# A change to a kernel

A Trainium2 kernel in raw Bass. Each change is traced through the code before it is run; then its result is given, and at the end why.

## The inputs

From the reference program:

~~~python
D_MODEL = 1024
BATCH = 1
SEQ = 512
DEPTH = 1
D_MIX = D_MODEL
ATT_WIDTH = D_MIX // 2
POOL_WIDTH = D_MIX - ATT_WIDTH
HEAD_DIM = 64
N_HEADS = ATT_WIDTH // HEAD_DIM
IDX_HEADS = 4
IDX_DIM = 64
IDX_ROPE_DIM = 32
INDEX_TOPK = 256
POOL_WINDOWS = (2, 4, 8, 16)
N_POOL_GROUPS = len(POOL_WINDOWS)
POOL_CH = POOL_WIDTH // N_POOL_GROUPS
D_FF = 2816
ROPE_THETA = 10000.0
NORM_EPS = 1e-6
Q_BLOCK = 128
IN_SPLITS = (ATT_WIDTH, ATT_WIDTH, ATT_WIDTH, IDX_HEADS * IDX_DIM, IDX_DIM, IDX_HEADS, POOL_WIDTH)
IN_COLS = sum(IN_SPLITS)
GRID_W = 64
CTX_LEN = 256
A_HEADS = 8
A_KV_HEADS = 2
A_GROUPS = A_HEADS // A_KV_HEADS
B_HEADS = 8
B_KV_HEADS = 2
B_GROUPS = B_HEADS // B_KV_HEADS
WINDOW = 128
BLOCK = 128
CONV_WIDTH = 3
LN_EPS = 1e-5
QK_EPS = 1e-6
N_MOD = 6
DEEPNORM_ALPHA = (2.0 * DEPTH) ** 0.25
DEEPNORM_BETA = (8.0 * DEPTH) ** -0.25
OFF_QA = 0
OFF_KA = OFF_QA + A_HEADS * HEAD_DIM
OFF_VA = OFF_KA + A_KV_HEADS * HEAD_DIM
OFF_QB = OFF_VA + A_KV_HEADS * HEAD_DIM
def setup_inputs(seed=0):
    out = dict(first_inputs(seed))
    for name, value in second_inputs(seed + 1).items():
        if name != "x":
            out[name + "_2"] = value
    return out
def setup_inputs(seed=0):
    import zlib
    import numpy as np
    out = dict(_drawn_inputs(seed))
    spreads = {}
    factors = {'ffn1_norm': 4.541,
     'mix_norm': 3.858,
     'q_norm': 8.0,
     'k_norm': 8.0,
     'ffn2_norm': 7.579,
     'ctx_2': 8.0,
     'c_ctx_2': 4.854,
     'b_mod_2': 6.121,
     'b_in_2': 8.0,
     'attn_sink_2': 8.0,
     'q_norm_g_2': 8.0,
     'k_norm_g_2': 8.0,
     'w_branch_a_2': 2.715,
     'w_branch_b_2': 3.194,
     'ln1_b_2': 2.873,
     'conv_b_2': 8.0,
     'ln2_b_2': 2.851}
    for name, (base, spread) in spreads.items():
        noise = np.random.default_rng([zlib.crc32(name.encode()), seed]).standard_normal(out[name].shape)
        drawn = base * np.exp(spread * noise) if base else spread * noise
        out[name] = jnp.asarray(drawn.astype(out[name].dtype))
    for name, factor in factors.items():
        out[name] = (out[name] * factor).astype(out[name].dtype)
    return out
~~~

## The kernel

This version passes the check below. Parts that the changes do not touch are left out, as marked.

~~~python
from contextlib import ExitStack
import numpy as np
import concourse.bass as bass
from concourse import mybir
F32 = mybir.dt.float32
F32R = mybir.dt.float32r
I32 = mybir.dt.int32
ALU = mybir.AluOpType
ACT = mybir.ActivationFunctionType
AX_X = mybir.AxisListType.X
P = 128
D = 1024
S = 512
KT = D // P
ST = S // P
# ... lines 16 to 20 left out
DH = 64
# ... lines 22 to 30 left out
RMS_EPS, QK_EPS, LN_EPS = 1e-6, 1e-6, 1e-5
# ... lines 32 to 39 left out
SLOTS = 4
# ... lines 41 to 53 left out
def constants():
# ... lines 55 to 62 left out
    before = np.where(col >= row, np.float32(0), neg)
    after = np.where(col <= row, np.float32(0), neg)
    zero = np.zeros((P, P), np.float32)
# ... lines 66 to 70 left out
        for where, half in parts:
# ... lines 72 to 84 left out
        self.engine, self.sem, self.n, self.links = engine, sem, 0, 0
    def link(self, instruction):
        instruction.then_inc(self.sem, 1)
        self.n, self.links = self.n + 1, self.links + 1
        self.engine.wait_ge(self.sem, self.n)
# ... lines 90 to 111 left out
def _build(nc, t, stack):
# ... lines 113 to 191 left out
    zero = sb("zero", 1)
# ... lines 193 to 195 left out
    rn = sb("rn", ST)
    small = sb("small", 4 * 64)
# ... lines 198 to 215 left out
    ssq = sb("ssq", 64)
# ... lines 217 to 220 left out
    exp_of_zero = sb("exp_of_zero", 1)
# ... lines 222 to 233 left out
    vec_rows = at("vec_rows", ("hid", ST * D), 4 * P)
# ... lines 235 to 238 left out
    ctx_nat = at("ctx_nat", ("kv", 0), CT * D)
# ... lines 240 to 276 left out
    sq2 = at("sq2", ("free", 4 * S), 2 * S)
    dev = at("dev", ("free", 10 * S), 2 * S)
    ln2_gB = at("ln2_gB", ("kv", 0), D)
    ln2_bB = at("ln2_bB", ("kv", D), D)
    out_nat = at("out_nat", ("free", 8 * S), ST * D)
    aff = at("aff", ("free", 8 * S), 2 * HS)
    ps = stack.enter_context(nc.psum_tensor("ps", [P, 8, 512], F32))
    def sem(name):
        return stack.enter_context(nc.semaphore(name))
# ... lines 286 to 289 left out
    raw_in = [sem(f"raw_in{j}") for j in range(SLOTS)]
# ... lines 291 to 294 left out
    slab_done = sem("slab_done")
    drained_v, drained_a = sem("drained_v"), sem("drained_a")
    v_step, a_step, p_step = sem("v_step"), sem("a_step"), sem("p_step")
# ... lines 298 to 320 left out
    exp_begun = sem("exp_begun")
# ... lines 322 to 326 left out
    low_zero = sem("low_zero")
    at_T, at_hi, at_lo = sem("at_T"), sem("at_hi"), sem("at_lo")
    gate_ready = sem("gate_ready")
    mean_sum, centred, scaled, shifted = sem("mean_sum"), sem("centred"), sem("scaled"), sem("shifted")
    normed_x, sq_added, act_low = sem("normed_x"), sem("sq_added"), sem("act_low")
# ... lines 332 to 337 stand in the diff
        for tile in range(ST):
            for head in range(NH):
                w = P * (tile + 1)
                yield dict(W=w,
                           products=[(0, [(qT1[:, ((tile % 2) * NH + head) * P:][:, 0:P],
# ... lines 343 to 346 left out
    def units2(q, kH, kL, v, out, banded):
        for tile in range(ST):
            for head in range(NH):
                kv = head // (NH // NKV)
                latents, context = [kv * (CTX + S) + CTX + n * P for n in range(-1, ST)], kv * (CTX + S)
                mask, col0 = zero[:, 0:1].broadcast_to([P, CTX + S]), 0
# ... lines 353 to 370 left out
    lower, upper = slice(0, DH), slice(DH, P)
# ... lines 372 to 383 left out
    ACT_BEFORE = {"f1": 0, "f2": 2 * KT, "f3": 5 * KT}
# ... lines 385 to 387 left out
    DVE_LOWS = 4
# ... lines 389 to 409 left out
    def tile(buf, n, w=S):
        return buf[:, bass.ds(n * w, w)]
    def bank(b, w=512, first=0):
        return ps[:, b, first:first + w]
# ... lines 414 to 431 left out
    def out_block(n):
        return out_nat[:, (n % ST) * D + (n // ST) * 512:][:, 0:512]
    block = stack.enter_context(nc.Block())
    def rotate(E, link, v, tmp, heads, groups, half, cos, sin, last=None):
# ... lines 436 to 465 left out
    def _(sp):
        for half in range(2):
# ... lines 468 to 482 left out
        for st in stages:
# ... lines 484 to 493 left out
            if st["name"] == "q":
                sp.wait_ge(mod_cols, 7)
                sp.wait_ge(slab_done, stage_of["idx"]["base"])
                sp.dma_start(pool_w[:].rearrange("c (g d) -> c g d", g=4),
                             t["pool_w"][0].rearrange("g c d -> c g d")).then_inc(misc_in, 16)
            if st["name"] == "f2_up2":
                sp.wait_ge(mod_cols, 12)
                sp.dma_start(bias2[:], t["b_in_2"][0:1, 0:1536].broadcast_to([P, 1536])).then_inc(bias_in, 16)
            if st["name"] == "f3_up1":
                sp.wait_ge(slab_done, stage_of["f3_up0"]["base"])
                sp.dma_start(ln2_gB[:], t["ln2_g_2"].broadcast_to([P, D])).then_inc(gb_in, 16)
                sp.dma_start(ln2_bB[:], t["ln2_b_2"].broadcast_to([P, D])).then_inc(gb_in, 16)
# ... lines 506 to 513 left out
    def _(pool):
# ... lines 515 to 530 left out
        link = chain.link
# ... lines 532 to 563 left out
        def normal_low(n):
# ... lines 565 to 567 left out
            G.tensor_tensor(half_of(actL, k, half), aff[:, (n % 2) * HS:][:, 0:HS], half_of(actH, k, half).bitcast(F32),
                            ALU.subtract).then_inc(act_low, 1)
        for st in stages:
# ... lines 571 to 585 left out
            else:
# ... lines 587 to 592 left out
                if st["name"] == "idx":
                    pool.wait_ge(slab_done, stage_of["ctxkv"]["base"])
                    pool.wait_ge(lo_ready, st["base"] * 2)
                    zero_halves(qiT, S, qi_zero)
                if st["name"] == "pool":
                    pool.wait_ge(slab_done, stage_of["idx"]["base"])
# ... lines 599 to 613 left out
    def _(pe):
# ... lines 615 to 630 left out
        def feature_tiles(name, opH, opL, ready, K=KT, drained=drained_v, after=None, late=None, peel=0, during=None, tail=None,
                          first=None, paired=False):
            st = stage_of[name]
            def body(i, js=range(SLOTS)):
                for j in js:
                    pe.wait_ge(lo_ready, (i * 4 + (st["base"] + j + 1)) * 2)
                    pe.wait_ge(drained, i * 4 + (drain_base[name] + j - 3))
                    for k in range(K):
                        if j == 0:
                            pe.wait_ge(ready[0], ready[1] + k + 1)
                        a = j * SLAB + k * P
                        mm = split_product(bank(j), wH[:, a:a + P], wL[:, a:a + P],
                                           opH[:, k * S:(k + 1) * S], opL[:, k * S:(k + 1) * S], k == 0, k == K - 1)
                        if during and (i, j, k) == (1, 0, 3):
                            during()
                        if tail and isinstance(i, int) and k < K - 1:
                            tail(j, k)
                    mm.then_inc(slab_done, 1)
                    if after and isinstance(i, int):
                        after(i, j)
                    if tail and isinstance(i, int):
                        tail(j, K - 1)
                    if late and j == 1 and not (isinstance(i, int) and i == 0):
                        late(i - 1)
            for i in range(peel):
                if i == 0 and first:
                    first()
                elif i == 0 and paired:
                    slab_pair(name, ready, K, after=after)
                    body(0, range(2, SLOTS))
# ... lines 661 to 665 left out
        def slab_pair(name, ready, K, after=None):
            st, d0 = stage_of[name], drain_base[name]
            for ks in (range(K - 1), (K - 1,)):
                for j in range(2):
                    for k in ks:
                        if k == 0:
                            pe.wait_ge(lo_ready, (st["base"] + j + 1) * 2)
                            pe.wait_ge(drained_v, d0 + j - 3)
                        if j == 0:
                            pe.wait_ge(ready[0], ready[1] + k + 1)
                        a = j * SLAB + k * P
                        mm = split_product(bank(j), wH[:, a:a + P], wL[:, a:a + P],
                                           hidH[:, k * S:(k + 1) * S], hidL[:, k * S:(k + 1) * S], k == 0, k == K - 1)
                        if k == K - 1:
                            mm.then_inc(slab_done, 1)
                            if after:
                                after(0, j)
        def token_tiles(name, width, bank0, before, after=None, tiles=None):
            st = stage_of[name]
            before()
            for j in range(SLOTS):
                pe.wait_ge(lo_ready, (st["base"] + j + 1) * 2)
                if tiles is not None:
                    pe.wait_ge(act_ready, tiles + 2 * j + 2)
# ... lines 690 to 697 left out
                mm.then_inc(slab_done, 1)
# ... lines 699 to 707 left out
        for k in range(KT):
            if k >= 4:
                pe.wait_ge(act_ready, k - 3)
            for q in range(ST):
                if k % 4 == 0:
                    pe.wait_ge(x_in[k // 4 * ST + q], 16)
                mm = nc.tensor.transpose(bank(2 + k % 4, P, q * P), xnat[:, q * D + k * P:q * D + (k + 1) * P], ident)
# ... lines 715 to 718 left out
        def first_slabs():
            for j, k0, k1, then in ((0, 0, 4, None), (1, 0, 4, vector_turns), (0, 4, 8, None), (1, 4, 8, None),
# ... lines 721 to 725 left out
                        pe.wait_ge(act_ready, k + 1)
                    a = j * SLAB + k * P
                    mm = split_product(bank(j), wH[:, a:a + P], wL[:, a:a + P],
                                       actH[:, k * S:(k + 1) * S], actL[:, k * S:(k + 1) * S], k == 0, k == KT - 1)
                if k1 == KT:
# ... lines 731 to 742 stand in the diff
            for j in range(2, SLOTS):
                pe.wait_ge(lo_ready, (st["base"] + j + 1) * 2)
                pe.wait_ge(drained_v, d0 + j - 3)
                for k in range(K):
                    a = j * SLAB + k * P
                    mm = split_product(bank(j), wH[:, a:a + P], wL[:, a:a + P],
                                       hidH[:, k * S:(k + 1) * S], hidL[:, k * S:(k + 1) * S], k == 0, k == K - 1)
                    early(j, k)
                mm.then_inc(slab_done, 1)
            for half in range(2):
                for j in range(SLOTS):
                    if half == 0:
                        pe.wait_ge(lo_ready, (st["base"] + 4 + j + 1) * 2)
                        pe.wait_ge(drained_v, d0 + j + 1)
                    else:
                        pe.wait_ge(half_drained, seen + j + 1)
                    for k in range(K):
# ... lines 760 to 781 stand in the diff
                for js in ((0, 1, 2), (3,)):
                    for k in range(KT):
                        for j in js:
                            if half == 0 and k == 0:
                                pe.wait_ge(lo_ready, (st["base"] + j + 1) * 2)
                                pe.wait_ge(drained_v, d0 + j - 3)
# ... lines 788 to 795 left out
                            if half == 1 and k == KT - 1:
                                mm.then_inc(slab_done, 1)
                        if (half, js, k) == (0, (0, 1, 2), 4):
                            moments(1)
                        if (half, js, k) == (0, (3,), 1):
                            spread_moments(1)
# ... lines 802 to 806 left out
        def up_down(name, hid0, first_hook, during=None):
            for n, (f0, nf) in enumerate(PARTS_OF[name]):
# ... lines 809 to 812 left out
                ready = (act_low, KT - DVE_LOWS) if name == "f3" else (act_ready, ACT_BEFORE[name])
                feature_tiles(f"{name}_up{n}", actH, actL, ready, after=hooked,
# ... lines 815 to 819 left out
                if name == "f1" and n < 2:
                    feature_tiles(f"f1_down{n}", hidH, hidL, (hid_ready, hid0 + f0), K=nf,
                                  after=ctx_sums(f"f1_down{n}"), peel=2, paired=True)
                    continue
                feature_tiles(f"{name}_down{n}", hidH, hidL, (hid_ready, hid0 + f0), K=nf,
# ... lines 825 to 840 left out
        def context_turn():
# ... lines 842 to 845 left out
            for k in range(KT):
                for q in range(CT):
                    mm = nc.tensor.transpose(bank(4 + k // 2, P, (k % 2) * CTX + q * P),
                                             ctx_nat[:, q * D + k * P:q * D + (k + 1) * P], ident)
# ... lines 850 to 860 left out
        for j in range(SLOTS):
# ... lines 862 to 874 left out
            mm.then_inc(slab_done, 1)
# ... lines 876 to 902 left out
        for j in range(SLOTS):
            pe.wait_ge(lo_ready, (st["base"] + j + 1) * 2)
            pe.wait_ge(drained_v, drain_base["ctxkv"] + j + 1)
            for k in range(KT):
# ... lines 907 to 909 left out
                if k == KT - 1:
                    mm.then_inc(slab_done, 1)
# ... lines 912 to 1033 left out
        def first_out1():
# ... lines 1035 to 1043 left out
            out1_part(0, range(4)).then_inc(slab_done, 1)
            pe.wait_ge(lo_ready, (base + 2) * 2)
            out1_part(1, range(4, KT))
            out1_part(1, range(4)).then_inc(slab_done, 1)
            out1_part(2, range(4)).then_inc(slab_done, 1)
            pe.wait_ge(lo_ready, (base + 4) * 2)
            out1_part(3, range(4, KT))
            out1_part(3, range(4)).then_inc(slab_done, 1)
# ... lines 1052 to 1055 left out
        token_tiles("proj0", 512, 4, before_proj0, tiles=3 * KT)
# ... lines 1057 to 1108 left out
        def merge(i):
            for j in range(SLOTS):
# ... lines 1111 to 1118 left out
                mm.then_inc(slab_done, 1)
# ... lines 1120 to 1129 left out
        def moments(half):
            pe.wait_ge(acc_done, ACC_TOTAL[2] + 4 * (half + 2))
            pe.wait_ge(sq_added, 4 * (half + 2))
            for q in (2 * half, 2 * half + 1):
                product(ps[:, 5, q:q + 1], acc[:, q * P:(q + 1) * P], ones[:, 0:1], True, True)
                mm = product(ps[:, 5, 4 + q:5 + q], sq[:, q * P:(q + 1) * P], ones[:, 0:1], True, True)
            mm.then_inc(row_sum, 1)
        def spread_moments(half):
            pe.wait_ge(rn_ready, 4 + half)
            for q in (2 * half, 2 * half + 1):
                product(bank(6, P, q * P), rn[:, q:q + 1].broadcast_to([P, P]), ident, True, True)
# ... lines 1141 to 1147 stand in the diff
        chain = Chain(act, a_step)
        link = chain.link
        act.dma_start(ident, t["const"][:, 0:P]).then_inc(const_in, 16)
        act.wait_ge(cleared, 1)
        act.dma_start(vec_rows[0:KT, 0:P], vec_sources[0][1].rearrange("(r c) -> r c", c=P)).then_inc(gain_in, 16)
# ... lines 1153 to 1159 left out
        def split(st, i, j):
# ... lines 1161 to 1164 left out
            if st["name"] != "f1_up0" or not isinstance(i, int):
                act.wait_ge(slab_done, i * 4 + (st["base"] + j - 3))
            for b in (a, a + w // 2):
                nc.scalar.activation(wH[:, b:b + w // 2], raw[:, b:b + w // 2], ACT.Copy).then_inc(hi_ready, 1)
        def slabs(name, per, drain, finish=None, unroll=False, last=None):
            st = stage_of[name]
            def body(i, then, k):
                for j in range(SLOTS):
# ... lines 1173 to 1188 left out
        nc.scalar.activation(gain0[:], bank(7, KT), ACT.Copy).then_inc(gain_ready, 1)
        act.wait_ge(gain_ready, 1)
        for k in range(KT):
            act.wait_ge(drained_v, k + 1)
            nc.scalar.activation(tile(actH, k), tile(x, k), ACT.Copy, scale=gain0[:, k:k + 1]).then_inc(act_hi, 1)
            if k in (1, 2, 4, 5):
                split(stage_of["f1_up0"], 0, (1, 2, 4, 5).index(k))
        for n in range(2 * ST):
# ... lines 1197 to 1199 left out
            nc.scalar.activation((sq, rB)[n % 2][:], xnat[:, q * D + half * 512:][:, 0:512], ACT.Square,
                                 accum_out=ssq[:, n:n + 1]).then_inc(sq_ready, 1)
        act.dma_start(const[:, P:], t["const"][:, P:]).then_inc(tables_in, 16)
        for dst, src in ((gain1[:, 0:DH], t["q_norm"]), (gain1[:, DH:], t["k_norm"]),
# ... lines 1204 to 1206 left out
            act.dma_start(dst, src.broadcast_to([P, src.shape[1]])).then_inc(misc_in, 16)
# ... lines 1208 to 1218 left out
        def silu(name):
            def drain(i, j):
# ... lines 1221 to 1223 left out
                else:
                    f = i * 2 + j // 2
                    act.wait_ge(h_ready, f + (SILU_BEFORE[name] + 1))
                    nc.scalar.activation(tile(hidH, f), h[:], ACT.Copy).then_inc(h_high, 1)
            return drain
        def normed(name, gain, acc0):
            def drain(i, j):
                m = i * 4 + j
                act.wait_ge(drained_v, i * 4 + (drain_base[name] + j + 1))
                nc.scalar.activation(tile(actH, m), tile(x, m), ACT.Copy, scale=col(gain, m)).then_inc(act_hi, 1)
                act.wait_ge(acc_done, i * 4 + (acc0 + j))
                nc.scalar.activation(sq[:], tile(x, m), ACT.Square).then_inc(sq_ready, 1)
# ... lines 1236 to 1250 left out
        def token_stage(name, bank0, into, width, wait=None, early=None, order=range(ST)):
# ... lines 1252 to 1254 left out
            act.wait_ge(slab_done, st["base"] + SLOTS)
# ... lines 1256 to 1258 left out
            for n, q in enumerate(order):
                if n == 2 and early:
                    early()
                nc.scalar.activation(into[:, q * width:(q + 1) * width], bank(bank0 + q, width), ACT.Copy,
                                     scale=rn[:, q:q + 1]).then_inc(drained_a, 1)
# ... lines 1264 to 1282 left out
        for j in range(SLOTS):
            if j == 3:
                relus(4, 12)
            act.wait_ge(slab_done, stage_of["pool"]["base"] + j + 1)
            nc.scalar.activation(tile(u_pool, j), bank(j), ACT.Copy).then_inc(drained_a, 1)
            split(stage_of["k"], 0, j)
            if j == 1:
                act.wait_ge(idx_T, 1)
                for half in (lower, upper):
                    nc.scalar.activation(kiT[half, :], ps[0:DH, 6, :], ACT.Copy).then_inc(idx_keys, 1)
# ... lines 1293 to 1297 left out
        def tile_columns(q):
# ... lines 1299 to 1301 left out
            for b, half in enumerate((lower, upper)):
                nc.scalar.activation(into[half, :, b, :], src[half], ACT.Copy).then_inc(qk_out, 1)
            act.wait_ge(qk_T, 2 * q + 2)
            nc.scalar.activation(kT1[:].rearrange("p (a s) -> p a s", a=4)[:, :, q * P:(q + 1) * P],
                                 bank(3).rearrange("p (a s) -> p a s", a=4), ACT.Copy).then_inc(qk_out, 1)
        def pool_high(g):
            act.wait_ge(pool_mm, g + 1)
            nc.scalar.activation(tile(hidH, 4 + g), bank(POOL_BANK[g]), ACT.Copy,
                                 scale=col("pool_scale", g)).then_inc(pool_hi, 1)
# ... lines 1311 to 1315 left out
        nc.scalar.activation(exp_of_zero[:], zero[:], ACT.Exp).then_inc(exp_begun, 1)
# ... lines 1317 to 1321 left out
        def attention(units, n0, probT, begin=None, during=None):
            def exps(n):
# ... lines 1324 to 1327 left out
                nc.scalar.activation(p, p, ACT.Exp, scale=-1.0, bias=stat[:, c:c + 1],
                                     accum_out=stat[:, 32 + c:33 + c]).then_inc(probs, 1)
            def copy(n):
# ... lines 1331 to 1334 left out
                nc.scalar.activation(probT[:, (n % 2) * 768:][:, 0:w], bank(4, w), ACT.Copy).then_inc(probT_a, 1)
# ... lines 1336 to 1352 left out
        for k in range(4):
            act.wait_ge(at_T, k + 1)
            nc.scalar.activation(tile(hidH, k), bank(AT1_BANK[k]), ACT.Copy).then_inc(at_hi, 1)
        load_mod(7)
        slabs("out1", 0, normed("out1", "ffn2_norm", ACC_TOTAL[1]))
        def modulated(i, j):
            m = i * 4 + j
            act.wait_ge(drained_v, i * 4 + (drain_base["f2_down2"] + j + 1))
            nc.scalar.activation(tile(actH, m), tile(x, m), ACT.Identity, scale=modc[:, bass.ds(m + 8, 1)],
                                 bias=modc[:, bass.ds(m, 1)]).then_inc(act_hi, 1)
# ... lines 1363 to 1367 left out
        def gate(i, j):
            act.wait_ge(slab_done, i * 4 + (stage_of["gates"]["base"] + j + 1))
            nc.scalar.activation(tile(gates, i * 4 + j), bank(j), ACT.Sigmoid,
                                 bias=col("b_gate", i * 4 + j)).then_inc(drained_a, 1)
        def turned_high(n):
            act.wait_ge(q2_T, max(n, 1) + 1)
            src, high, _, copy = turned(n)
            nc.scalar.activation(high, src, ACT.Copy).then_inc(q2_hi, 1)
            if copy is not None:
                nc.scalar.activation(copy, src, ACT.Copy).then_inc(k2_hi, 1)
        def last_gates(i):
# ... lines 1379 to 1387 left out
            nc.scalar.activation(exp_of_zero[:], zero[:], ACT.Exp).then_inc(exp_begun, 1)
            split(stage_of["merge"], 0, 2)
        def during2(n):
            u = n - len(group1)
            if u == 0:
                act.wait_ge(slab_done, stage_of["merge"]["base"])
                nc.scalar.activation(tile(gates, 15), bank(3), ACT.Identity, bias=col("b_gate", 15)).then_inc(drained_a, 1)
# ... lines 1395 to 1400 left out
        for k in range(KT):
            act.wait_ge(at_T, 4 + k + 1)
            nc.scalar.activation(tile(actH, k), bank(k), ACT.Copy).then_inc(at_hi, 1)
# ... lines 1404 to 1406 left out
        def square(e):
# ... lines 1408 to 1410 left out
            nc.scalar.activation(part(sq2, e), part(dev, e), ACT.Square).then_inc(sq_ready, 1)
        def affine(n):
# ... lines 1413 to 1418 left out
            for into, done in ((aff[:, (n % 2) * HS:][:, 0:HS], shifted), (half_of(actH, k, half), act_hi)):
                nc.scalar.activation(into, half_of(x, k, half), ACT.Identity, scale=ln_col[:, k:k + 1],
                                     bias=ln_col[:, KT + k:KT + k + 1]).then_inc(done, 1)
# ... lines 1422 to 1443 left out
        def conv(name, n0):
            def drain(i, j):
                chan = i * 2 + (PARTS3[n0][0] + j // 2 + (NF if j % 2 else 0))
                buf = (cg, cu)[j % 2][:, (j // 2) * S:(j // 2 + 1) * S]
                act.wait_ge(slab_done, i * 4 + (stage_of[name]["base"] + j + 1))
                act.wait_ge(hid_ready, i * 2 + (2 * (NF + KT) + PARTS3[n0][0] + j // 2 - 1))
                nc.scalar.activation(buf, bank(j), ACT.Identity, scale=col("conv_w1", chan),
                                     bias=col("conv_b", chan)).then_inc(conv_c, 1)
                if j % 2:
                    gbuf = cg[:, (j // 2) * S:(j // 2 + 1) * S]
                    act.wait_ge(drained_v, i * 4 + (drain_base[name] + j))
                    nc.scalar.activation(gbuf, gbuf, ACT.Silu).then_inc(silu_ready, 1)
            return drain
# ... lines 1457 to 1474 stand in the diff
        link = chain.link
        V = nc.vector
        def rsqrt(out, v, w, last=None, room=None):
            a, y = small[:, 64:64 + w], out if room is None else room
            link(V.tensor_scalar(y.bitcast(I32), v.bitcast(I32), 1, None, ALU.logical_shift_right))
            link(V.tensor_scalar(y.bitcast(I32), y.bitcast(I32), -1.0, RSQRT_MAGIC, ALU.mult, ALU.add))
            for step in range(3):
                link(V.tensor_tensor(a, v, y, ALU.mult))
                link(V.scalar_tensor_tensor(a, a, -0.5, y, ALU.mult, ALU.mult))
                ins = V.scalar_tensor_tensor(out if step == 2 else y, a, 1.5, y, ALU.add, ALU.mult)
                if step == 2 and last is not None:
                    ins.then_inc(last[0], 1)
                    dve.wait_ge(*last)
                else:
                    link(ins)
        def row_scale(n, eps):
            dve.wait_ge(row_sum, n)
            link(V.tensor_scalar(small[:, 0:ST], bank(4, ST), eps, None, ALU.add))
            row_root(n)
        def row_root(n):
            rsqrt(rn[:], small[:, 0:ST], ST, last=(rn_ready, n + 1), room=bank(4, ST, 64) if n else None)
# ... lines 1496 to 1505 left out
        for k in range(KT + 1):
# ... lines 1507 to 1509 left out
            if k:
                dve.wait_ge(act_hi, k)
                V.scalar_tensor_tensor(tile(actL, k - 1), bank(2 + (k - 1) % 4), gain0[:, k - 1:k],
                                       tile(actH, k - 1).bitcast(F32), ALU.mult, ALU.subtract).then_inc(act_ready, 1)
# ... lines 1514 to 1517 left out
        V.tensor_tensor(small[:, 0:ST], ssq[:, 0:ST], ssq[:, ST:2 * ST], ALU.add).then_inc(acc_done, KT)
        dve.wait_ge(acc_done, KT)
        link(V.tensor_scalar(small[:, 0:ST], small[:, 0:ST], 1.0 / D, RMS_EPS, ALU.mult, ALU.add))
# ... lines 1521 to 1544 left out
        def hidden(name, i, q, hid0):
            st, d0 = stage_of[name], drain_base[name]
            f = i * 2 + q
            dve.wait_ge(slab_done, i * 4 + (st["base"] + 2 * q + 1))
            V.tensor_tensor(g1[:], bank(2 * q), rB[:], ALU.mult).then_inc(drained_v, 1)
            dve.wait_ge(slab_done, i * 4 + (st["base"] + 2 * q + 2))
            V.tensor_tensor(ur[:], bank(2 * q + 1), rB[:], ALU.mult).then_inc(drained_v, 1)
            dve.wait_ge(drained_v, i * 4 + (d0 + 2 * q + 2))
# ... lines 1553 to 1555 left out
            V.tensor_tensor(tile(hidL, f), h[:], tile(hidH, f).bitcast(F32), ALU.subtract).then_inc(hid_ready, 1)
            dve.wait_ge(hid_ready, f + (hid0 + 1))
        def add_down(name):
            st, d0 = stage_of[name], drain_base[name]
            def body(i, hook=None):
                for j in range(SLOTS):
                    m = i * 4 + j
                    if hook:
                        hook(i, j)
                    dve.wait_ge(slab_done, i * 4 + (st["base"] + j + 1))
# ... lines 1566 to 1571 left out
            dve.wait_ge(drained_v, d0 + KT)
# ... lines 1573 to 1581 left out
        def last_down(name, scale, gain, act0, hi0, sq0, acc0):
            st, d0 = stage_of[name], drain_base[name]
            link(V.memset(acc[:], 0.0))
            def body(i):
                for j in range(SLOTS):
                    m = i * 4 + j
                    dve.wait_ge(slab_done, i * 4 + (st["base"] + j + 1))
                    V.scalar_tensor_tensor(tile(x, m), bank(j), scale, tile(x, m), ALU.mult, ALU.add).then_inc(drained_v, 1)
                    dve.wait_ge(drained_v, i * 4 + (d0 + j + 1))
                    dve.wait_ge(act_hi, i * 4 + (hi0 + j + 1))
                    V.scalar_tensor_tensor(tile(actL, m), tile(x, m), col(gain, m), tile(actH, m).bitcast(F32),
                                           ALU.mult, ALU.subtract).then_inc(act_ready, 1)
# ... lines 1594 to 1597 left out
        def context_operand():
            dve.wait_ge(ctx_T, 1)
            for k in range(KT):
# ... lines 1601 to 1605 left out
                V.tensor_tensor(lo, h[:, (k % 2) * CTX:][:, 0:CTX], hi.bitcast(F32), ALU.subtract).then_inc(hc_ready, 1)
# ... lines 1607 to 1644 left out
        for g, v in ((0, vA), (1, vB)):
            dve.wait_ge(slab_done, stage_of["ctxkv"]["base"] + 2 * g + 2)
# ... lines 1647 to 1743 left out
        def attention(units, n0, probT, during=None):
            def logits(n):
# ... lines 1746 to 1752 left out
                V.tensor_tensor_reduce(out=prob_of(n)[:, 0:u["W"]], in0=src, in1=u["mask"],
                                       scale=-(DH ** -0.5), scalar=start, op0=ALU.add, op1=ALU.min,
                                       accum_out=stat[:, c:c + 1]).then_inc(logit, 1)
# ... lines 1756 to 1816 left out
        st, d0 = stage_of["f2_down2"], drain_base["f2_down2"]
# ... lines 1818 to 1877 left out
        def merge(i):
            for j in range(SLOTS):
                m = i * 4 + j
                dve.wait_ge(slab_done, i * 4 + (stage_of["merge"]["base"] + j + 1))
# ... lines 1882 to 1886 left out
                V.tensor_tensor(tile(hidL, m), mA[:], tile(hidH, m).bitcast(F32), ALU.subtract).then_inc(hid_ready, 1)
                dve.wait_ge(hid_ready, i * 4 + (2 * NF + KT + j + 1))
        chain.loop(0, 2, 12, merge)
        def gated_tile(name, i, j, gate0):
            m = i * 4 + j
            dve.wait_ge(slab_done, i * 4 + (stage_of[name]["base"] + j + 1))
            V.scalar_tensor_tensor(tile(x, m), bank(j), modc[:, bass.ds(m + gate0, 1)], tile(x, m),
                                   ALU.mult, ALU.add).then_inc(drained_v, 1)
        def half_tile(name, half, j, gate0, seen):
            m = 4 + j
            xh = half_of(x, m, half)
            if half:
                dve.wait_ge(slab_done, stage_of[name]["base"] + m + 1)
            else:
                dve.wait_ge(half_done, seen + j + 1)
            V.scalar_tensor_tensor(xh, bank(j, HS, half * HS), modc[:, gate0 + m:gate0 + m + 1], xh,
                                   ALU.mult, ALU.add).then_inc(drained_v if half else half_drained, 1)
# ... lines 1904 to 1914 left out
        mu, c, md = (ln_mean[:, g * ST:(g + 1) * ST] for g in range(3))
        def centre(e):
# ... lines 1917 to 1919 left out
            V.tensor_tensor(part(dev, e), x[:, k * S + first:][:, 0:w], rB[:, first:first + w],
                            ALU.subtract).then_inc(centred, 1)
        def add_square(e):
            _, first, w = SQUARED[e]
            dve.wait_ge(sq_ready, base + e + 1)
            V.tensor_tensor(sq[:, first:first + w], sq[:, first:first + w], part(sq2, e), ALU.add).then_inc(sq_added, 1)
# ... lines 1926 to 1930 left out
        def second_tile(half, j):
# ... lines 1932 to 1934 left out
            else:
                dve.wait_ge(half_drained, j + 1)
# ... lines 1937 to 1940 left out
        def moments(half):
            two = slice(2 * half, 2 * half + 2)
            dve.wait_ge(row_sum, 3 + half)
            link(V.tensor_copy(mu[:, two], ps[:, 5, 2 * half:2 * half + 2]))
            again = bank(5, 2, 16)
            link(V.tensor_tensor(md[:, two], ps[:, 5, 2 * half:2 * half + 2], c[:, two], ALU.subtract))
            link(V.tensor_tensor(again, ps[:, 5, 2 * half:2 * half + 2], c[:, two], ALU.subtract))
            link(V.tensor_tensor(md[:, two], md[:, two], again, ALU.mult))
            link(V.scalar_tensor_tensor(small[:, two], ps[:, 5, 4 + 2 * half:6 + 2 * half], LN_EPS, md[:, two],
                                        ALU.add, ALU.subtract))
            rsqrt(rn[:, two], small[:, two], 2, last=(rn_ready, 4 + half), room=bank(5, 2, 20))
        def normal(n):
            half, k = n // KT, n % KT
            xh = half_of(x, k, half)
            link(V.tensor_tensor(xh, xh, bank(7, HS, half * HS), ALU.subtract))
            V.tensor_tensor(xh, xh, bank(6, HS, half * HS), ALU.mult).then_inc(normed_x, 1)
        def low(n):
# ... lines 1958 to 1960 left out
            V.tensor_tensor(half_of(actL, k, half), aff[:, (n % 2) * HS:][:, 0:HS], half_of(actH, k, half).bitcast(F32),
                            ALU.subtract).then_inc(act_ready, 1)
# ... lines 1963 to 1979 left out
        for j in range(SLOTS):
# ... lines 1981 to 1985 left out
        moments(0)
# ... lines 1987 to 2015 left out
        moments(1)
# ... lines 2017 to 2019 left out
        def conv(i, n):
# ... lines 2021 to 2023 left out
            for j in range(SLOTS):
# ... lines 2025 to 2031 left out
                if j % 2:
# ... lines 2033 to 2037 left out
                    V.tensor_tensor(tile(hidL, i * 2 + q), h3[:], tile(hidH, i * 2 + q).bitcast(F32),
                                    ALU.subtract).then_inc(hid_ready, 1)
# ... lines 2040 to 2043 left out
                for k in range(KT):
                    link(V.tensor_scalar(tile(x, k), tile(x, k), ln_out[:, k:k + 1], ln_out[:, KT + k:KT + k + 1],
                                         ALU.mult, ALU.add))
            if n < 2:
                residual(f"f3_down{n}", 40)
# ... lines 2049 to 2105 stand in the diff
          "w_branch_a_2", "w_branch_b_2", "w_out_2", "ln1_g_2", "ln1_b_2", "w_up_2", "conv_w_2", "conv_b_2",
          "w_down_2", "ln2_g_2", "ln2_b_2"]
def kernel(**inputs):
    import concourse.bacc as bacc
    from concourse.bass_utils import run_bass_kernel_spmd
# ... lines 2111 to 2118 left out
    t["out"] = nc.dram_tensor("out_0", (1, S, D), F32, kind="ExternalOutput").ap()
# ... lines 2120 to 2122 left out
~~~

## The check

Each version is built for the chip and then run in the instruction-level simulator with its race detector on. The run must end, and the outputs must be finite and agree with the reference within bounds. A version can fail by a data race, a semaphore race, a deadlock, NaN or inf, wrong values, a read of memory that it has not written, or a refusal by the build. The simulator fills memory that was never written with NaN and refuses most reads of bytes that still belong to an earlier tile.

## Change 1, to the kernel above

~~~diff
--- before.py
+++ after.py
@@ -332,6 +332,7 @@
     conv_c, conv_act = sem("conv_c"), sem("conv_act")
     fin_T, fin_sum, fin_mean, fin_sq, fin_copy = (sem(n) for n in (
         "fin_T", "fin_sum", "fin_mean", "fin_sq", "fin_copy"))
+    fin_var, fin_root = sem("fin_var"), sem("fin_root")
     half_done, half_drained = sem("half_done"), sem("half_drained")
     fin_v, gb_in, stored = sem("fin_v"), sem("gb_in"), sem("stored")
     def units1():
@@ -731,12 +732,12 @@
                     mm.then_inc(slab_done, 1)
                 if then:
                     then()
-        def natural(n, tiles, ready):
+        def natural(n, ks=range(4)):
             half, q = n // ST, n % ST
-            for k in range(4):
-                pe.wait_ge(*ready(k))
+            for k in ks:
                 mm = nc.tensor.transpose(bank(4 + q, P, k * P), x[:, (4 * half + k) * S + q * P:][:, 0:P], ident)
-            mm.then_inc(fin_T, 1)
+            if 3 in ks:
+                mm.then_inc(fin_T, 1)
         def token_halves(name, ready, K, seen, early, hook):
             st, d0 = stage_of[name], drain_base[name]
             slab_pair(name, ready, K)
@@ -760,22 +761,30 @@
                         a = j * SLAB + k * P
                         mm = split_product(bank(j, HS, half * HS), wH[:, a:a + P], wL[:, a:a + P],
                                            half_of(hidH, k, half), half_of(hidL, k, half), k == 0, k == K - 1)
-                    mm.then_inc(slab_done if half else half_done, 1)
-                    hook(half, j)
+                        if k == K - 1:
+                            mm.then_inc(slab_done if half else half_done, 1)
+                        hook(half, j, k)
         def last_down(ready, K):
             d0 = drain_base["f3_down2"]
-            def hook(half, j):
-                if half == 0 and j in (1, 2):
+            def hook(half, j, k):
+                if half == 0 and j in (1, 2) and k == K - 1:
+                    pe.wait_ge(drained_v, d0 + 4)
                     for q in (2 * j - 2, 2 * j - 1):
-                        natural(q, range(4), lambda k: (drained_v, d0 + k + 1))
-                if half == 1 and j == 1:
+                        natural(q)
+                if (half, j, k) == (1, 0, 3):
+                    pe.wait_ge(fin_sum, ST)
+                    pe.wait_ge(half_drained, 2 * 4)
                     for q in range(2):
-                        pe.wait_ge(fin_sum, q + 1)
-                        natural(ST + q, range(4), lambda k: (half_drained, 4 + k + 1))
+                        natural(ST + q)
+                if (half, j, k) == (1, 2, K - 1):
+                    pe.wait_ge(drained_v, d0 + 6)
+                    for q in range(2, ST):
+                        natural(ST + q, (0, 1))
             token_halves("f3_down2", ready, K, 4, lambda j, k: None, hook)
-            for q in range(2, ST):
-                pe.wait_ge(fin_sum, q + 1)
-                natural(ST + q, range(4), lambda k: (drained_v, d0 + 4 + k + 1))
+            for k in (2, 3):
+                pe.wait_ge(drained_v, d0 + 4 + k + 1)
+                for q in range(2, ST):
+                    natural(ST + q, (k,))
         def third_slabs():
             st, d0 = stage_of["f3_up0"], drain_base["f3_up0"]
             for half in range(2):
@@ -1141,7 +1150,8 @@
                 mm = product(bank(7, P, q * P), ln_mean[:, q:q + 1].broadcast_to([P, P]), ident, True, True)
             mm.then_inc(row_bcast, 1)
         token_halves("out2", (hid_ready, 2 * (NF + KT) - KT), KT, 0, provisional_mean,
-                     lambda half, j: moments(0) if (half, j) == (1, 0) else spread_moments(0) if (half, j) == (1, 2) else None)
+                     lambda half, j, k: None if k < KT - 1 or half == 0 else
+                     moments(0) if j == 0 else spread_moments(0) if j == 2 else None)
         up_down("f3", 2 * (NF + KT), None)
     @block.scalar
     def _(act):
@@ -1457,18 +1467,37 @@
         for n in range(len(PARTS)):
             slabs(f"f3_up{n}", 0, conv(f"f3_up{n}", n))
             slabs(f"f3_down{n}", 0, nothing)
-        for q in range(ST):
-            act.wait_ge(fin_T, q + 1)
-            nc.scalar.activation(out_block(q), bank(4 + q), ACT.Copy, accum_out=ssq[:, q:q + 1]).then_inc(fin_sum, 1)
-        act.wait_ge(fin_mean, 1)
-        for n in range(2 * ST):
+        def copied(n):
+            act.wait_ge(fin_T, n + 1)
+            nc.scalar.activation(out_block(n), bank(4 + n % ST), ACT.Copy,
+                                 accum_out=ssq[:, (0, 20)[n // ST] + n % ST:][:, 0:1]).then_inc(fin_sum, 1)
+        def squared(n):
             q = n % ST
-            if n >= ST:
-                act.wait_ge(fin_copy, q + 1)
             if n >= 2:
                 act.wait_ge(fin_sq, n - 1)
-            nc.scalar.activation(tile(sq2, n % 2), out_block(n), ACT.Square, scale=D ** -0.5, bias=ssq[:, 8 + q:9 + q],
-                                 accum_out=ssq[:, 32 + n:33 + n]).then_inc(fin_sq, 1)
+            nc.scalar.activation(tile(sq2, n % 2), bank(4 + q) if n >= ST else out_block(n), ACT.Square, scale=D ** -0.5,
+                                 bias=ssq[:, 8 + q:9 + q], accum_out=ssq[:, 32 + n:33 + n]).then_inc(fin_sq, 1)
+        def deviation(pair):
+            act.wait_ge(fin_var, pair + 1)
+            nc.scalar.activation(small[:, 16 + 2 * pair:18 + 2 * pair], small[:, 2 * pair:2 * pair + 2],
+                                 ACT.Sqrt).then_inc(fin_root, 1)
+        for q in range(ST):
+            copied(q)
+        act.wait_ge(fin_mean, 1)
+        nc.scalar.activation(exp_of_zero[:], zero[:], ACT.Sqrt).then_inc(exp_begun, 1)
+        for n in range(ST):
+            squared(n)
+        for n in range(ST, ST + 2):
+            copied(n)
+        for n in range(ST, ST + 2):
+            squared(n)
+        deviation(0)
+        for n in range(ST + 2, 2 * ST):
+            act.wait_ge(fin_T, 2 * ST)
+            if n == 2 * ST - 1:
+                act.wait_ge(fin_copy, 1)
+            squared(n)
+        deviation(1)
     @block.vector
     def _(dve):
         chain = Chain(dve, v_step)
@@ -2049,57 +2078,81 @@
         for j in range(SLOTS):
             gated_tile("f3_down2", 0, j, 40)
         total, c_bias, c_half, c_neg = ssq[:, 0:ST], ssq[:, 8:8 + ST], ssq[:, 12:12 + ST], ssq[:, 16:16 + ST]
-        rest, md, m2, mu_neg = ssq[:, 20:20 + ST], ssq[:, 24:24 + ST], ssq[:, 28:28 + ST], ssq[:, 40:40 + ST]
+        rest, md, m2, mean = ssq[:, 20:20 + ST], ssq[:, 24:24 + ST], ssq[:, 28:28 + ST], ssq[:, 40:40 + ST]
         squares, var = (ssq[:, 32:32 + ST], ssq[:, 36:36 + ST]), small[:, 0:ST]
-        def final_mean(q0):
-            for q in (q0, q0 + 1):
-                dve.wait_ge(fin_T, ST + q + 1)
-                V.tensor_tensor_reduce(out=out_block(ST + q), in0=bank(4 + q),
-                                       in1=zero[:, 0:1].broadcast_to([P, S]), scale=1.0, scalar=0.0,
-                                       op0=ALU.add, op1=ALU.add, accum_out=rest[:, q:q + 1]).then_inc(fin_copy, 1)
-            dve.wait_ge(fin_copy, q0 + 2)
-            two = slice(q0, q0 + 2)
+        def turned_sum(q):
+            V.tensor_tensor_reduce(out=out_block(ST + q), in0=bank(4 + q), in1=zero[:, 0:1].broadcast_to([P, S]),
+                                   scale=1.0, scalar=0.0, op0=ALU.add, op1=ALU.add,
+                                   accum_out=rest[:, q:q + 1]).then_inc(fin_copy, 1)
+        def final_mean(pair):
+            two = slice(2 * pair, 2 * pair + 2)
             link(V.scalar_tensor_tensor(md[:, two], rest[:, two], 1.0 / D, c_half[:, two], ALU.mult, ALU.add))
-            link(V.tensor_tensor(mu_neg[:, two], c_neg[:, two], md[:, two], ALU.subtract))
+            link(V.tensor_tensor(mean[:, two], md[:, two], c_neg[:, two], ALU.subtract))
+            link(V.tensor_tensor(m2[:, two], md[:, two], md[:, two], ALU.mult))
+            dve.wait_ge(fin_sq, 2 * pair + 2)
+            link(V.scalar_tensor_tensor(m2[:, two], squares[0][:, two], LN_EPS, m2[:, two], ALU.add, ALU.subtract))
+        def final_var(pair):
+            two = slice(2 * pair, 2 * pair + 2)
+            dve.wait_ge(fin_sq, ST + 2 * pair + 2)
+            V.tensor_tensor(var[:, two], m2[:, two], squares[1][:, two], ALU.add).then_inc(fin_var, 1)
+            dve.wait_ge(fin_var, pair + 1)
         def gained_block(q, half):
             o = out_block(half * ST + q)
-            dve.wait_ge(fin_sq, half * ST + q + 1)
-            V.scalar_tensor_tensor(o, o, mu_neg[:, q:q + 1], ln2_gB[:, half * 512:half * 512 + 512], ALU.add, ALU.mult)
-        def final_rn(q0):
-            two = slice(q0, q0 + 2)
-            link(V.tensor_tensor(m2[:, two], md[:, two], md[:, two], ALU.mult))
-            dve.wait_ge(fin_sq, ST + q0 + 2)
-            link(V.scalar_tensor_tensor(var[:, two], squares[0][:, two], LN_EPS, squares[1][:, two], ALU.add, ALU.add))
-            link(V.tensor_tensor(var[:, two], var[:, two], m2[:, two], ALU.subtract))
-            rsqrt(rn[:, two], var[:, two], 2)
+            if half == 0:
+                dve.wait_ge(fin_sq, q + 1)
+            V.scalar_tensor_tensor(o, o, mean[:, q:q + 1], ln2_gB[:, half * 512:half * 512 + 512], ALU.subtract, ALU.mult)
+        def final_root(pair):
+            two = slice(2 * pair, 2 * pair + 2)
+            y, v, a = rn[:, two], var[:, two], small[:, 64:66]
+            dve.wait_ge(fin_root, pair + 1)
+            link(V.reciprocal(y, small[:, 16 + 2 * pair:18 + 2 * pair]))
+            link(V.tensor_tensor(a, v, y, ALU.mult))
+            link(V.scalar_tensor_tensor(a, a, -0.5, y, ALU.mult, ALU.mult))
+            link(V.scalar_tensor_tensor(y, a, 1.5, y, ALU.add, ALU.mult))
         def last_block(q, half):
             o = out_block(half * ST + q)
             V.scalar_tensor_tensor(o, o, rn[:, q:q + 1], ln2_bB[:, half * 512:half * 512 + 512],
                                    ALU.mult, ALU.add).then_inc(fin_v, 1)
-        for j in range(SLOTS):
+        for j in range(3):
             half_tile("f3_down2", 0, j, 40, 4)
         dve.wait_ge(fin_sum, ST)
         link(V.tensor_scalar(c_neg, total, -2.0 / D, None, ALU.mult))
         link(V.tensor_scalar(c_half, total, -1.0 / D, None, ALU.mult))
         V.tensor_scalar(c_bias, total, -2.0 * D ** -1.5, None, ALU.mult).then_inc(fin_mean, 1)
-        for j in range(2):
-            half_tile("f3_down2", 1, j, 40, 4)
+        half_tile("f3_down2", 0, 3, 40, 4)
+        half_tile("f3_down2", 1, 0, 40, 4)
         dve.wait_ge(gb_in, 32)
+        dve.wait_ge(fin_sum, ST + 2)
         final_mean(0)
+        gained_block(0, 0)
+        gained_block(1, 0)
+        half_tile("f3_down2", 1, 1, 40, 4)
+        final_var(0)
+        gained_block(0, 1)
+        final_root(0)
+        half_tile("f3_down2", 1, 2, 40, 4)
+        gained_block(1, 1)
+        last_block(0, 0)
+        last_block(0, 1)
+        half_tile("f3_down2", 1, 3, 40, 4)
+        last_block(1, 0)
+        dve.wait_ge(fin_T, 2 * ST)
+        turned_sum(3)
+        dve.wait_ge(fin_sq, ST + 3)
+        turned_sum(2)
+        dve.wait_ge(fin_copy, 2)
+        final_mean(1)
+        final_var(1)
+        last_block(1, 1)
+        gained_block(2, 0)
+        final_root(1)
+        gained_block(2, 1)
+        last_block(2, 0)
+        last_block(2, 1)
         for half in range(2):
-            gained_block(0, half)
-        final_rn(0)
-        half_tile("f3_down2", 1, 2, 40, 4)
+            gained_block(3, half)
         for half in range(2):
-            last_block(0, half)
-        half_tile("f3_down2", 1, 3, 40, 4)
-        final_mean(2)
-        for half, q in ((0, 1), (1, 1), (0, 2), (0, 3), (1, 2), (1, 3)):
-            gained_block(q, half)
-        final_rn(2)
-        for q in range(1, ST):
-            for half in range(2):
-                last_block(q, half)
+            last_block(3, half)
 _NAMES = ["x", "ffn1_norm", "ffn1_w_gate", "ffn1_w_up", "ffn1_w_down", "mix_norm", "w_in", "q_norm", "k_norm",
           "pool_w", "pool_scale", "w_out", "ffn2_norm", "ffn2_w_gate", "ffn2_w_up", "ffn2_w_down", "c_2", "ctx_2",
           "c_ctx_2", "w_mod_2", "b_mod_2", "w_in_2", "b_in_2", "attn_sink_2", "q_norm_g_2", "k_norm_g_2",
~~~

### Trace

1. The hunks in order.
- Semaphores: adds `fin_var`, `fin_root`.
- `natural`: takes `ks`, loses its per-k wait, and increments `fin_T` only if 3 is in `ks`. Banks 4 to 7, source `x`.
- `token_halves`: the hook is called per k, and `mm.then_inc` moves under `k == K - 1`.
- `last_down`: new waits on `drained_v`, `fin_sum`, `half_drained`; the transposes of tokens 2, 3 are split by k.
- out2 hook: gains a k argument.
- ACT tail: `copied`, `squared`, `deviation`, a Sqrt into `exp_of_zero`; uses `ssq` columns 0-3, 20-23, 32-39, `small` 16-19 and banks 4-7.
- DVE tail: `turned_sum`, `final_mean`, `final_var`, `final_root`, and a new order of half tiles, gained blocks and last blocks on `out_nat`.

2. `fin_T` counts. Half 0 gives `natural(0..3)` with all ks: 1 to 4. At (1, 0, 3) `natural(4)`, `natural(5)`: 5, 6. `natural(6, (0, 1))` and `natural(7, (0, 1))` add none, nor does the k=2 trip; the k=3 trip gives 7 and 8. The Trainium skill's TensorE page says MATMULs complete in program order, so each count covers the earlier transposes. ACT waits 1..6 and 8; DVE waits 8. The counts agree.

3. Do the transposes read finished `x`? Half 0 reads tiles 0-3 after `pe.wait_ge(drained_v, d0 + 4)`, the four `gated_tile` increments. Tokens 0, 1 of tiles 4-7 need the four half-0 updates: these take `half_drained` from 4 to 8, and the wait is 8. Tokens 2, 3 with k=0, 1 need `half_tile(...,1,0)` and `(1,1)`: `drained_v` d0+5, d0+6, wait d0+6. Then k=2 waits d0+7 and k=3 waits d0+8. All covered.

4. Bank reuse. Banks 4, 5 are rewritten at (1, 0, 3) and banks 6, 7 at (1, 2, K-1), both after `pe.wait_ge(fin_sum, ST)`, meaning ACT has copied all four. ACT then reads 4, 5 twice, and DVE no longer reads them. For banks 6 and 7, ACT and DVE both wait `fin_T` 8. DVE `turned_sum(3)` reads bank 7 while ACT `squared(6)` reads bank 6. DVE waits `fin_sq` ST+3 = 7, so `squared(6)` has ended before `turned_sum(2)` reads bank 6. ACT waits `fin_copy` 1, so `turned_sum(3)` has ended before `squared(7)` reads bank 7. No PSUM collision.

5. Can the engines lock? PE at (1, 0, 3) waits `half_drained` 8. DVE reaches `half_tile(0, 3)` after `fin_sum` 4, which needs only `fin_T` 4, already issued in half 0, and `half_done` 8 comes from half 0 j=3. PE goes on. DVE next needs `slab_done` base+5, then `fin_sum` 6; ACT gets there through `fin_mean` 1, `squared(0..3)`, and `fin_T` 6. PE at (1, 2, K-1) needs d0+6 from `half_tile(1, 1)`, whose own need is base+6, posted at j=1. `final_var(0)` needs `fin_sq` 6; `deviation(0)` needs `fin_var` 1; `final_root(0)` needs `fin_root` 1. Pair 1 runs likewise with 8, 2, 2. No cycle. The (1, 0, 3) hook needs K above 3; the part sizes are left out.

6. The out2 hook: `moments(0)` at (1, 0, KT-1) and `spread_moments(0)` at (1, 2, KT-1), the same points as before.

7. Values. `c_half` = -T/D, `c_neg` = -2T/D. `md` = rest/D - T/D; `mean` = md + 2T/D = (T + rest)/D. The squares are centred at 2T/D, so the variance is squares0 + eps - md² + squares1, as built through `m2` and `var`. `gained_block` subtracts `mean`. `final_root` takes the reciprocal of the ACT Sqrt and one step y(1.5 - 0.5vy²). Correct.

8. First writers: `rest` columns 0, 1 come from `copied(4)`, `copied(5)` (`fin_sum` 6 waited), columns 2, 3 from `turned_sum` (`fin_copy` 2 waited). `small[:, 16:20]` is written by `deviation` before the reciprocals. `gained_block(q, 0)` overwrites what ACT squared, after `fin_sq` q+1. For half 1 ACT reads PSUM, so no such wait is needed. The order of `last_block` remains (0,0), (0,1), (1,0) and so on, so the meaning of `fin_v` counts is unchanged.

9. Same-engine dependences on `out_nat`. `gained_block` writes `o` with no increment, and `last_block` reads `o` with no wait. What separates them? The old tail always had `final_rn`, whose `link` waits came after the gained blocks. New tail:
- blocks (0,0) and (0,1): `final_root(0)` links between; covered.
- block (1,0): `final_var` and `final_root(0)` between; covered.
- block (1,1): gained before `turned_sum`; `fin_copy` 2 and `final_mean(1)` links between; covered.
- block (2,0): `final_root(1)` between; covered.

10. Block (2,1): the sequence is `final_root(1)`, `gained_block(2, 1)`, `last_block(2, 0)`, `last_block(2, 1)`. `gained_block` with half=1 skips its only wait, and `last_block` has none. So the write of `out_block(6)` and its read two instructions later have no semaphore between them. For tile 3: `gained_block(3, 0)`, `gained_block(3, 1)`, `last_block(3, 0)`, `last_block(3, 1)`. The wait `fin_sq` 4 is on ACT's counter, already met, and precedes the writes. Blocks (3,0) and (3,1) have the same gap.

11. Does queue order or the one intervening instruction order the pair? The Trainium skill's VectorE page says the pipeline drain is not a visibility fence and that a same-engine read-after-write needs a semaphore. It also measured that one intervening DVE op removes the stale read on the chip, so on silicon values could come out right. The check, however, looks for accesses that nothing orders. The code's own habits bear on this: `squared` alternates two `sq2` buffers, so its rewrite is already one instruction away, yet it still waits `fin_sq` n-1 for its own earlier write. `moments` also links `md`, though `again` lies between it and its use. One intervening instruction is therefore not treated as an order there.

12. `exp_of_zero` is rewritten by the Sqrt warm-up. ACT has since waited on events downstream of its later activations (`fin_mean` follows `fin_sum`), so this write is ordered behind the old one.

13. Weighing: counts, banks, arithmetic and progress hold. The remaining fault is the unordered write and read of `out_block(6)`, then `out_block(3)` and `out_block(7)`, on VectorE, present on every schedule. The forecast is a data race, first at `last_block(2, 1)`. The doubt left is whether the detector accepts an intervening instruction as order.

Verdict before the run: it fails with a data race (chance of passing: 17 in 100).

### Result

The version failed with a data race.

~~~text
RaceCondition: Single-core race (core 0)
READ(out_nat_132) without proper synchronization with prior op WRITE(out_nat_132) which is DVE instruction #1536, but this READ is only synchronized with DVE instructions through #1535.
Prior Instruction I-17928 : DVE TensorScalarPtr wait:S[v_step]>=631 out=[dt.float32@out_nat_132_set+2560:[[4096, 128], [1, 512]]] in=[dt.float32@out_nat_132_set+2560:[[4096, 128], [1, 512]], dt.float32@ssq_set+42:[[64, 128], [1, 1]], dt.float32@ln2_gB_130_set+512:[[1024, 128], [1, 512]]] op0=AluOpType.subtract reverse0=False op1=AluOpType.mult reverse1=False apply_transpose=False is_tensor_scalar_addr=False is_scalar_tensor_tensor=True is_tensor_tensor_scan=False negate_second_output=False 
Current Instruction I-17930 : DVE TensorScalarPtr out=[dt.float32@out_nat_132_set+2560:[[4096, 128], [1, 512]]] in=[dt.float32@out_nat_132_set+2560:[[4096, 128], [1, 512]], dt.float32@rn_set+2:[[4, 128], [1, 1]], dt.float32@ln2_bB_131_set+512:[[1024, 128], [1, 512]]] op0=AluOpType.mult reverse0=False op1=AluOpType.add reverse1=False apply_transpose=False is_tensor_scalar_addr=False is_scalar_tensor_tensor=True is_tensor_tensor_scan=False negate_second_output=False  update:S[fin_v]++1
~~~

## Trying a fix

Step 10 found it. DVE #1536 (I-17928) is `gained_block(2, 1)`, I-17930 is `last_block(2, 1)`, and `out_nat_132_set+2560` is `out_block(6)`; synchronization stops at #1535. Linking the write inside `gained_block` orders this pair and tile 3's two pairs alike.

~~~diff
--- before.py
+++ after.py
@@ -2101,5 +2101,6 @@
             if half == 0:
                 dve.wait_ge(fin_sq, q + 1)
-            V.scalar_tensor_tensor(o, o, mean[:, q:q + 1], ln2_gB[:, half * 512:half * 512 + 512], ALU.subtract, ALU.mult)
+            link(V.scalar_tensor_tensor(o, o, mean[:, q:q + 1], ln2_gB[:, half * 512:half * 512 + 512],
+                                        ALU.subtract, ALU.mult))
         def final_root(pair):
             two = slice(2 * pair, 2 * pair + 2)
~~~

Each gained write now increments `v_step`, and VectorE waits for that count before its next instruction, so every `last_block` reads a completed block. `Chain` counts the added increments itself, and the wait depends only on VectorE's own earlier instruction, so no cycle arises. The arithmetic and the `fin_v` order stay as they were. The remaining risk is a second fault in the rearranged tail that the first report hid, or a left-out use of `v_step`; both seem small. Chance of passing: 88 in 100.

The patched version passed the check.

The pass confirms that the linked write orders all eight blocks, the three exposed pairs included, and cures the race; the patched version was not run on a chip. It adds more order than needed: the first five gained blocks were already covered, and VectorE may no longer overlap `gained_block(2, 1)` with `last_block(2, 0)`, nor `gained_block(3, 0)` with `gained_block(3, 1)`. The change's new order of the tail stays.

## Why change 1 failed

For the detector, a read after a write on VectorE needs a semaphore wait or an explicit drain that shows the write complete; the Trainium skill's VectorE page says that such a read needs a semaphore. A wait that stands after the write but counts only earlier work does not serve. Before the change the links of `final_rn` stood between every gained block and its `last_block`.

On a chip each exposed pair has one DVE instruction between, and the page measured that one such op removed the stale read. Whether that covers these widths is not run, so harm is unclear.

The trace in hindsight. Steps 9 to 11 decided it. One detail is false: step 1 gives `ssq` columns 20-23 to the ACT tail, but `copied` is called only for n = 0 to 5, so ACT writes columns 20 and 21, and `turned_sum` on VectorE writes 22 and 23, as step 8 has it. Nothing else rests on it. Step 11's doubt is settled by the result: the detector does not take an intervening DVE instruction as order. Step 5's part sizes rested on left-out lines; the patched version, which keeps that hook, ended its run.

To carry over. When a reordering moves a multi-instruction in-place update past the linked instructions that stood between its write and its read, check each write and read pair on one engine for an explicit drain or a semaphore wait, between the two, the wait being on the completion of the write or of something ordered after it. For the detector an intervening instruction alone does not count.
